# A change to a kernel

A Trainium2 kernel in raw Bass. Each change is traced through the code before it is run; then its result is given, and at the end why.

## The inputs

From the reference program:

~~~python
D_MODEL = 1024
BATCH = 1
SEQ = 512
DEPTH = 2
DEC_BATCH = 8
DEC_SEQ = 8
PAST_LEN = 4096
PAGE_SIZE = 128
N_META = 16
N_MIXERS = 2
SC_WIDTH = 3
CF_WIDTH = 31
D_SC = D_MODEL
D_CF = D_MODEL
N_GROUPS = 4
EXPERTS_PER_GROUP = 8
N_EXPERTS = N_GROUPS * EXPERTS_PER_GROUP
TOP_K = 2
D_EXPERT = D_MODEL // 4
ALPHA = float((2 * DEPTH) ** 0.25)
BETA = float((8 * DEPTH) ** -0.25)
N_A = (DEPTH + 1) // 2
N_B = DEPTH // 2
LN_EPS = 1e-5
kernel_name = "hybrid_shortconv_conformer_hmoe_step"
_drawn_inputs = setup_inputs
def setup_inputs(seed: int = 0) -> dict:
    key = jax.random.key(seed)
    ks = jax.random.split(key, 32)
    f32 = jnp.float32
    nrm = lambda k, shape, s: jax.random.normal(k, shape, f32) * s
    d, F = D_MODEL, D_EXPERT
    return {
        "x_prompt": nrm(ks[0], (BATCH, SEQ, d), 1.0),
        "x_sample": nrm(ks[1], (DEC_BATCH, DEC_SEQ, d), 1.0),
        "state_conv_a": nrm(ks[2], (N_A, DEC_BATCH, SC_WIDTH - 1, D_SC), 1.0),
        "state_conv_b": nrm(ks[3], (N_B, DEC_BATCH, CF_WIDTH - 1, D_CF), 1.0),
        "meta_tokens": nrm(ks[4], (N_META, d), 1.0),
        "sc_w_in": nrm(ks[5], (N_A, d, 3 * D_SC), d ** -0.5),
        "sc_conv_w": nrm(ks[6], (N_A, SC_WIDTH, D_SC), SC_WIDTH ** -0.5),
        "sc_w_out": nrm(ks[7], (N_A, D_SC, d), BETA * D_SC ** -0.5),
        "cf_w_pw1": nrm(ks[8], (N_B, d, 2 * D_CF), d ** -0.5),
        "cf_b_pw1": nrm(ks[9], (N_B, 2 * D_CF), 0.02),
        "cf_conv_w": nrm(ks[10], (N_B, CF_WIDTH, D_CF), CF_WIDTH ** -0.5),
        "cf_conv_b": nrm(ks[11], (N_B, D_CF), 0.02),
        "cf_ln_g": 1.0 + nrm(ks[12], (N_B, D_CF), 0.02),
        "cf_ln_b": nrm(ks[13], (N_B, D_CF), 0.02),
        "cf_w_pw2": nrm(ks[14], (N_B, D_CF, d), BETA * D_CF ** -0.5),
        "cf_b_pw2": nrm(ks[15], (N_B, d), 0.02),
        "ln1_g": 1.0 + nrm(ks[16], (DEPTH, d), 0.02),
        "ln1_b": nrm(ks[17], (DEPTH, d), 0.02),
        "ln2_g": 1.0 + nrm(ks[18], (DEPTH, d), 0.02),
        "ln2_b": nrm(ks[19], (DEPTH, d), 0.02),
        "rt_group_w": nrm(ks[20], (DEPTH, d, N_GROUPS), d ** -0.5),
        "rt_group_b": nrm(ks[21], (DEPTH, N_GROUPS), 0.01),
        "rt_expert_w": nrm(ks[22], (DEPTH, d, N_EXPERTS), d ** -0.5),
        "rt_expert_b": nrm(ks[23], (DEPTH, N_EXPERTS), 0.01),
        "moe_w_gate": nrm(ks[24], (DEPTH, N_EXPERTS, d, F), d ** -0.5),
        "moe_w_up": nrm(ks[25], (DEPTH, N_EXPERTS, d, F), d ** -0.5),
        "moe_w_down": nrm(ks[26], (DEPTH, N_EXPERTS, F, d), BETA * F ** -0.5),
    }
def setup_inputs(seed=0):
    import zlib
    import numpy as np
    out = dict(_drawn_inputs(seed))
    spreads = {}
    factors = {'cf_conv_b': 5.497,
     'cf_ln_g': 17.641,
     'cf_ln_b': 37.373,
     'cf_b_pw2': 16.217,
     'rt_group_b': 114.414,
     'rt_expert_b': 6.693}
    for name, (base, spread) in spreads.items():
        noise = np.random.default_rng([zlib.crc32(name.encode()), seed]).standard_normal(out[name].shape)
        drawn = base * np.exp(spread * noise) if base else spread * noise
        out[name] = __import__('jax').numpy.asarray(drawn.astype(out[name].dtype))
    for name, factor in factors.items():
        out[name] = (out[name] * factor).astype(out[name].dtype)
    return out
~~~

## The kernel

This version passes the check below. Parts that the changes do not touch are left out, as marked.

~~~python
from contextlib import ExitStack
import concourse.bass as bass
from concourse import mybir
ALU = mybir.AluOpType
ACT = mybir.ActivationFunctionType
F32 = mybir.dt.float32
F32R = mybir.dt.float32r
I32 = mybir.dt.int32
U32 = mybir.dt.uint32
BF16 = mybir.dt.bfloat16
AX = mybir.AxisListType.X
P = 128
BANK = 512
ALPHA = 4.0 ** 0.25
LN_EPS = 1e-5
def build_decoder_step(nc, x_prompt, x_sample, state_a, state_b, meta, sc_w_in, sc_conv_w, sc_w_out,
                       cf_w1, cf_b1, cf_conv_w, cf_conv_b, cf_ln_g, cf_ln_b, cf_w2, cf_b2,
                       ln1_g, ln1_b, ln2_g, ln2_b, rg_w, rg_b, re_w, re_b, w_gate, w_up, w_down,
                       y_prompt, y_sample, new_a_prompt, new_b_prompt, new_a_sample, new_b_sample):
    _, SEQ, D = x_prompt.shape
    NS, DS, _ = x_sample.shape
    META = meta.shape[0]
    DEPTH, E, _, F = w_gate.shape
    G = rg_w.shape[2]
    EG = E // G
    KA, KB = sc_conv_w.shape[1], cf_conv_w.shape[1]
    HA, HB = KA - 1, KB - 1
    NP = META + SEQ
    T = NP + NS * DS
    NT = -(-T // P)
    ROWS = [min(P, T - t * P) for t in range(NT)]
    C = D // P
    HALF = T // 2
    PH = NP - HALF
    assert NP > HALF and NP - (NT - 1) * P == META and T % 2 == 0 and HALF <= BANK
    WA = HA + NP
    LA = WA + NS * (HA + DS)
    WB = HB + NP
    LB = WB + NS * (HB + DS)
    SA = HA + NS * HA
    SB = HB + NS * DS
    PAIRS = 2 * T
    XROWS = PAIRS + P
    TILES = (PAIRS - E) // P + E
    TAB = 48
    assert TILES + 2 <= TAB <= P and PAIRS > 2 * P
    T_RANK, T_ROW, T_ROWS, T_EXPERT, T_RAW, T_UPTO, T_LAST = (i * TAB for i in range(7))
    EARLY = 2
    SLOT = 3 * C * F
    SLOTS = 4
    SHARED = SLOTS - 1
    assert E % SLOTS == 0
    WIN_BLOCKS = 2
    PW_BLOCKS = 3
    DH = D // 2
    with ExitStack() as ctx:
        def sb(name, shape, dt=F32):
            return ctx.enter_context(nc.sbuf_tensor(name, shape, dt))
        def sem(name):
            return ctx.enter_context(nc.semaphore(name))
        ps = ctx.enter_context(nc.psum_tensor("ps", [P, 8, BANK], F32))
        B_TURN, B_RANK, B_LOGIT = 6, 4, 5
        B_GU, B_HIDT, B_Y = 0, 1, 2
        DIAGS = 8
        ring = sb("ring", [P, SHARED * SLOT + C * T + DIAGS * P + C * SB])
# ... lines 66 to 75 left out
        KC = C // 2
# ... lines 77 to 82 left out
        NV = KA * C + 2 * C + 3 * C
# ... lines 84 to 119 left out
        PE_CONVS = (1, 4)
        DVE_CONVS = [j for j in range(C) if j not in PE_CONVS]
        glu_of = {j: glu[i % 2] for i, j in enumerate(DVE_CONVS)} | {j: glu[2 + i] for i, j in enumerate(PE_CONVS)}
        CUT = 20
        PLAN_B = [("P", 0), ("P", 1), ("P", 2), ("P", 3), ("C", 1, 0, CUT), ("P", 4), ("P", 5), ("C", 1, CUT, KB),
                  ("P", 6), ("P", 7), ("C", 4, 0, KB)]
        assert C == 8
        NHB = NS * HB // 2
# ... lines 128 to 131 left out
        FK = F // P
        parts = [v[:].rearrange("p k t -> p (k t)") for v in (hT_hi, hT_lo)]
        a_hi, a_lo = [v[:, 0:2 * D].rearrange("p (i n) -> p i n", i=2) for v in parts]
        b_hi, b_lo = [v[:, 2 * D:4 * D].rearrange("p (i n) -> p i n", i=2) for v in parts]
# ... lines 136 to 142 left out
        NB = len(picked)
# ... lines 144 to 147 left out
        KBR = KB * C // 2
        cfrows = [work[0:KBR, P * (1 + i):P * (2 + i)] for i in range(2)]
        harows = work[0:NS * HA, 3 * P:3 * P + D]
        xs = [nc.dram_tensor(f"x_sorted{l}", (XROWS, D), F32).ap() for l in range(DEPTH)]
        ys = [nc.dram_tensor(f"y_sorted{l}", (XROWS, D), F32).ap() for l in range(DEPTH)]
        def sc_tap(k, j): return cvec[:, k * C + j:k * C + j + 1]
        def bias_a(j): return cvec[:, KA * C + j:KA * C + j + 1]
        def bias_g(j): return cvec[:, KA * C + C + j:KA * C + C + j + 1]
        def conv_b(j): return cvec[:, KA * C + 2 * C + j:KA * C + 2 * C + j + 1]
        def cln_g(j): return cvec[:, KA * C + 3 * C + j:KA * C + 3 * C + j + 1]
        def cln_b(j): return cvec[:, KA * C + 4 * C + j:KA * C + 4 * C + j + 1]
        def cf_tap(k, j): return cvec[:, NV + k * C + j:NV + k * C + j + 1]
        h_turn = h[:].rearrange("p t (q k) -> p t k q", k=C)
        def seqs(ap, width):
            return ap.rearrange("p (s w) -> p s w", w=width)
# ... lines 163 to 179 left out
        weights_ready = sem("weights_ready")
# ... lines 181 to 204 left out
        L = range(DEPTH)
# ... lines 206 to 215 left out
        a_hi_ready, a_lo_ready, a_used = [[sem(f"{n}{l}") for l in L] for n in ("a_hi_ready", "a_lo_ready", "a_used")]
        b_hi_ready, b_lo_ready, b_used = [[sem(f"{n}{l}") for l in L] for n in ("b_hi_ready", "b_lo_ready", "b_used")]
# ... lines 218 to 224 left out
        out_stored = sem("out_stored")
        NWIN, NWOUT = C // WIN_BLOCKS, 2
        NPW, NPW2 = -(-C // PW_BLOCKS), 2
        MIX_SLOTS = [NWIN + NWOUT, NPW + NPW2]
        SEQ_MIX = [0, MIX_SLOTS[0] + E]
        SEQ_EXP = [MIX_SLOTS[0], MIX_SLOTS[0] + E + MIX_SLOTS[1]]
        MIX_PLACES = [(0, 1, 2), (1, 2, 0)]
        def place(n):
            layer = 0 if n < SEQ_MIX[1] else 1
            if n >= SEQ_EXP[layer]:
                return (n - SEQ_EXP[layer]) % SLOTS
            return MIX_PLACES[layer][(n - SEQ_MIX[layer]) % 3]
        def prior(n):
            return max((m for m in range(n) if place(m) == place(n)), default=None)
        class Product:
            def __init__(self, index, n, col, pitch, frees):
                self.index, self.n, self.col, self.pitch, self.frees = index, n, col, pitch, frees
        def products(layer):
            out = []
            for j in range(C):
                per = WIN_BLOCKS if layer == 0 else PW_BLOCKS
                nb = min(per, C - j // per * per)
                groups = 3 if layer == 0 else 2
                for r in range(groups):
                    out.append(Product(groups * j + r, SEQ_MIX[layer] + j // per, (r * nb + j % per) * P,
                                       groups * nb * P, r == groups - 1 and j % per == nb - 1))
            return out
        PRODUCTS = [products(0), products(1)]
        SPLITS = [0, 2 * len(PRODUCTS[0])]
        def raw_chunk(p, c):
            w = slot(p.n)[:, 0:C * p.pitch].rearrange("p (k c) -> p k c", k=C)
            return w[:, c * KC:(c + 1) * KC, p.col:p.col + P]
        LAG = 2
        def slot(n):
            return ring[:, place(n) * SLOT:(place(n) + 1) * SLOT]
        ring_chunks = ring[:, 0:SLOTS * SLOT].rearrange("p (s u q n) -> p s u q n", s=SLOTS, u=3, n=2 * F)
        def gu_chunk(place, c):
            return ring_chunks[:, bass.ds(place, 1), 0:2, c, :]
        def down_chunk(place, k):
            return ring_chunks[:, bass.ds(place, 1), 2, 2 * k:2 * k + 2, :]
        def as_chunk(ap):
            return ap.rearrange("p (o q n) -> p o q n", o=1, q=2)
        def rank_of(eng, s):
            r = eng.value_load(tab[0:1, bass.ds(s + T_RANK, 1)], min_val=0, max_val=E - 1)
            return r, r % SLOTS
        def gu_number(s, c):
            return c if isinstance(s, int) and s == 0 else 4 * s - 2 + c
        def last_tile(eng):
            return eng.value_load(tab[0:1, T_LAST:T_LAST + 1], min_val=PAIRS // P - 1, max_val=TILES - 1)
        def tile_before_last(eng):
            return eng.value_load(tab[0:1, T_LAST + 1:T_LAST + 2], min_val=PAIRS // P - 2, max_val=TILES - 2)
        block = ctx.enter_context(nc.Block())
        @block.sync
        def _(sp):
            given = [0] * SLOTS
            def load_mixer(n, pieces):
                for dst, src in pieces:
                    sp.dma_start(dst, src).then_inc(slot_loaded[place(n)], 16)
                    given[place(n)] += 16
            def mixer_pieces(layer, i):
# ... lines 285 to 301 left out
            def load_expert(layer, r, number=None):
# ... lines 303 to 311 left out
                for dst, src in ((s[:, 0:u], w_gate[layer, e1].rearrange("e (p k) f -> p (e k f)", k=C)),
                                 (s[:, u:2 * u], w_up[layer, e1].rearrange("e (p k) f -> p (e k f)", k=C)),
                                 (s[:, 2 * u:3 * u], w_down[layer, e1].rearrange("e (p k) d -> p (e k d)", k=FK))):
                    sp.dma_start(dst, src, **cond).then_inc(slot_loaded[r % SLOTS], 16)
            def pass_on(n):
                sp.wait_ge(slot_loaded[place(n)], given[place(n)])
                sp.sem_inc(weights_ready, 1)
            for layer in L:
                if layer > 0:
                    sp.wait_ge(tab_ready, layer)
                for i in range(MIX_SLOTS[layer] + SLOTS):
                    n = SEQ_MIX[layer] + i
                    if n >= LAG:
                        pass_on(n - LAG)
                    m = prior(n)
                    if i == MIX_SLOTS[layer] + EARLY:
                        sp.wait_ge(tab_ready, layer + 1)
                        sp.wait_ge(x_loaded[layer], 32)
                    if m is not None and place(n) != SHARED:
                        if layer > 0 and m < SEQ_MIX[layer]:
                            at = T_UPTO + m - SEQ_EXP[layer - 1]
                            upto = sp.value_load(tab[0:1, at:at + 1], min_val=0, max_val=TILES)
                            sp.wait_ge(y_done[layer - 1], upto + 1)
                        else:
                            used = sum(MIX_SLOTS[:layer]) + m - SEQ_MIX[layer] + 1
                            sp.wait_ge(mixer_slots_used, used)
                    if n == 1:
                        for t in range(NT):
                            sp.wait_ge(h_loaded[t], 16 if 0 < t < NT - 1 else 32)
                        sp.wait_ge(rows_loaded, 16 * 8)
                    if i < MIX_SLOTS[layer]:
# ... lines 343 to 362 left out
            for t in range(NT):
# ... lines 364 to 366 left out
                r0 = t * P + lo - META
                sp.dma_start(y_prompt[0, r0:r0 + hi - lo, :], h[lo:hi, t, :]).then_inc(out_stored, 16)
                if t == NT - 1:
                    sp.dma_start(y_sample.rearrange("s t d -> (s t) d"), h[META:ROWS[t], t, :]).then_inc(out_stored, 16)
            sp.wait_ge(out_stored, 16 * (NT + 1))
        @block.scalar
        def _(act):
# ... lines 374 to 400 left out
            def load_ln_params(i):
                gp, bp = ((ln1_g, ln1_b), (ln2_g, ln2_b))[i % 2]
                act.dma_start(lnp[:, 0, :], gp[i // 2].partition_broadcast(P)).then_inc(lnp_loaded, 16)
                act.dma_start(lnp[:, 1, :], bp[i // 2].partition_broadcast(P)).then_inc(lnp_loaded, 16)
# ... lines 405 to 408 left out
            def copy_hT(m):
                t, n = m % NT, ROWS[m % NT]
                act.wait_ge(h_turned, m + 1)
                for i in range(1 if m // NT % 2 else 2):
                    src = ps[:, B_TURN + i, :].rearrange("p (k n) -> p k n", n=P)[:, :, 0:n]
                    if m // NT % 2:
                        last = nc.scalar.copy(xT[:, 0:KC, 0:n], src)
                    else:
                        last = nc.scalar.copy(hT_hi[:, i * KC:(i + 1) * KC, t * P:t * P + n], src)
                last.then_inc(hT_act, 1)
            def split_hi(layer, p):
                act.wait_ge(weights_ready, p.n + 1)
                for c in range(2):
                    i = SPLITS[layer] + 2 * p.index + c
                    if i >= 2:
                        act.wait_ge(w_used, i - 1)
                    nc.scalar.copy(w_hi[:, i % 2], raw_chunk(p, c)).then_inc(w_hi_ready, 1)
            def scale_h(t, signal):
                nc.scalar.mul(h[0:ROWS[t], t, :], h[0:ROWS[t], t, :], ALPHA).then_inc(signal, 1)
            def normalise(m):
                t, n = m % NT, ROWS[m % NT]
                act.wait_ge(var_ready, m + 1)
                nc.scalar.activation(sd[0:n, t, 0:1], mv[0:n, t, 1:2], ACT.Sqrt, bias=eps[0:n, 0:1]).then_inc(sd_ready, 1)
                act.wait_ge(rstd_ready, m + 1)
                nc.scalar.activation(h[0:n, t, :], h[0:n, t, :], ACT.Identity, bias=sd[0:n, t, 2:3],
                                     scale=sd[0:n, t, 1:2]).then_inc(ln_applied, 1)
            def state_rows(layer, n):
                act.wait_ge(state_turned, layer + 1)
                if layer == 0:
                    act.wait_ge(pads_stored, 32)
                else:
                    act.wait_ge(hist_turned, 2)
                for i in range(2):
                    last = nc.scalar.copy(stage[0:n, i * DH:(i + 1) * DH], ps[0:n, 4 + i, :])
                last.then_inc(state_act, 1)
                act.wait_ge(state_act, layer + 1)
            def experts(l):
                act.wait_ge(tab_ready, l + 1)
                last, before_last = last_tile(act), tile_before_last(act)
                def load_x(s):
                    row = act.value_load(tab[0:1, bass.ds(s + T_ROW, 1)], min_val=0, max_val=PAIRS)
                    rows = act.value_load(tab[0:1, bass.ds(s + T_ROWS, 1)], min_val=0, max_val=T)
                    act.dma_start(x_rows[0:P // 2], xs[l][bass.ds(row, P // 2), :]).then_inc(x_loaded[l], 16)
                    act.dma_start(x_rows[P // 2:P], xs[l][bass.ds(row + P // 2, P // 2), :],
                                  cond=rows > P // 2).then_inc(x_loaded[l], 16)
                def copy_xT(s):
                    act.wait_ge(x_turned[l], s + 1)
                    nc.scalar.copy(xT_hi.rearrange("p (b k) n -> p b (k n)", b=2),
                                   ps[:, B_TURN:B_TURN + 2, :]).then_inc(xT_act[l], 1)
                def hi_gu(s, used_a, used_b):
                    for c in range(2, 4):
                        if used_b is not None:
                            act.wait_ge(b_used[l], used_b + c - 1)
                        nc.scalar.copy(as_chunk(b_hi[:, c - 2]), gu_chunk(s, c)).then_inc(b_hi_ready[l], 1)
                    for c in range(2):
                        if used_a is not None:
                            act.wait_ge(a_used[l], used_a + c + 1)
                        nc.scalar.copy(as_chunk(a_hi[:, c]), gu_chunk(s, c)).then_inc(a_hi_ready[l], 1)
                def store_y(s, first):
                    row = act.value_load(tab[0:1, bass.ds(s + T_ROW, 1)], min_val=0, max_val=PAIRS)
                    rows = act.value_load(tab[0:1, bass.ds(s + T_ROWS, 1)], min_val=0, max_val=T)
                    act.wait_ge(y_done[l], s + 2)
                    if not first:
                        act.wait_ge(y_stored[l], 32 * s)
                    nc.scalar.copy(y_rows[:, 0:DH], ps[:, B_Y, :]).then_inc(y_act[l], 1)
                    act.wait_ge(y_act[l], s + 1)
                    act.wait_ge(y_dve[l], s + 1)
                    act.dma_start(ys[l][bass.ds(row, P // 2), :], y_rows[0:P // 2]).then_inc(y_stored[l], 16)
                    act.dma_start(ys[l][bass.ds(row + P // 2, P // 2), :], y_rows[P // 2:P],
                                  cond=rows > P // 2).then_inc(y_stored[l], 16)
                def body(s, before, first=False, ends=False):
                    if before is not None:
                        _, slot_down = rank_of(act, before)
                    if not ends:
                        rank, slot_next = rank_of(act, s + 1)
                    if before is not None:
                        act.wait_ge(a_used[l], 4 * s)
                        for k in range(FK):
                            nc.scalar.copy(as_chunk(a_hi[:, k]), down_chunk(slot_down, k)).then_inc(a_hi_ready[l], 1)
                    act.wait_ge(gu_done[l], s + 1)
                    if before is not None:
                        act.wait_ge(hid_done[l], s)
                    nc.scalar.activation(silu_sb, ps[:, B_GU, 0:F], ACT.Silu).then_inc(silu_done[l], 1)
                    copy_xT(s + 1)
                    load_x(s + 2)
                    if not ends:
                        act.wait_ge(weights_ready, rank + (SEQ_EXP[l] + 1))
                        hi_gu(slot_next, 4 * s, 2 * s)
                    if before is not None:
                        store_y(before, first)
                    act.wait_ge(hid_turned[l], s + 1)
                    nc.scalar.copy(hidT_hi, ps[:, B_HIDT, 0:F].rearrange("p (k n) -> p k n", k=FK)).then_inc(hidT_act[l], 1)
                act.wait_ge(scattered, 16 * 2 * NT * (l + 1))
                act.wait_ge(pads_stored, 32)
                load_x(0)
                rank, slot_first = rank_of(act, 0)
                act.wait_ge(weights_ready, rank + (SEQ_EXP[l] + 1))
                hi_gu(slot_first, None, None)
                copy_xT(0)
                load_x(1)
                for t in range(2):
                    scale_h(t, h_scaled)
                body(0, None)
                body(1, 0, first=True)
                with act.Fori(2, last) as s:
                    body(s, s - 1)
                body(last, before_last, ends=True)
                _, slot_down = rank_of(act, last)
                for k in range(FK):
                    act.wait_ge(a_used[l], 4 * last + (k + 1))
                    nc.scalar.copy(as_chunk(a_hi[:, k]), down_chunk(slot_down, k)).then_inc(a_hi_ready[l], 1)
                store_y(last, False)
                for t in range(2, NT):
                    scale_h(t, h_scaled)
                act.wait_ge(x_loaded[l], (last + 3) * 32)
                act.wait_ge(y_stored[l], (last + 1) * 32)
                act.sem_inc(ys_complete, 1)
# ... lines 526 to 528 left out
            nc.scalar.copy(cvec[:], ps[:, 0, 0:NV + KB * C])
            nc.scalar.copy(hist_a[:].rearrange("p c n -> p (c n)"), ps[:, 1, 0:C * NS * HA]).then_inc(rows_act, 1)
            for t in range(NT):
                scale_h(t, h_scaled)
# ... lines 533 to 575 left out
                def load_history(i):
                    act.dma_start(hb_rows, hb_dram[i * NHB:(i + 1) * NHB, :]).then_inc(hist_loaded, 16)
                def read_history(i):
                    act.wait_ge(hist_turned, i + 1)
                    for b in range(2):
                        last = nc.scalar.copy(mixT[:, 4 * b:4 * b + 4, i * NHB:(i + 1) * NHB],
                                              ps[:, 6 + b, 0:4 * NHB].rearrange("p (j n) -> p j n", n=NHB))
                    last.then_inc(hist_read, 1)
                def sigmoid(j):
                    act.wait_ge(g_done, 2 * j + 1)
                    if j >= 2:
                        act.wait_ge(glu_done, j - 1)
                    pair = 2 * ((2 * j) % 3)
                    nc.scalar.activation(sig[j % 2].rearrange("p (a n) -> p a n", a=2), ps[:, pair:pair + 2, 0:HALF],
                                         ACT.Sigmoid, bias=bias_g(j)).then_inc(sig_done, 1)
                def read_conv(i):
                    j = PE_CONVS[i]
                    act.wait_ge(pe_conv_done, i + 1)
                    nc.scalar.activation(mixT[:, j, :].rearrange("p (a n) -> p a n", a=2), ps[:, 6:8, 0:HALF],
                                         ACT.Identity, bias=conv_b(j)).then_inc(pe_conv_read, 1)
# ... lines 596 to 636 left out
        def _(pool):
            done = [0]
            def step(ins):
                done[0] += 1
                ins.then_inc(pool_step, 1)
                pool.wait_ge(pool_step, done[0])
# ... lines 643 to 654 left out
            def split_lo(layer, p):
                for c in range(2):
                    i = SPLITS[layer] + 2 * p.index + c
                    pool.wait_ge(w_hi_ready, i + 1)
                    nc.gpsimd.tensor_tensor(w_lo[:, i % 2], raw_chunk(p, c), w_hi[:, i % 2].bitcast(F32),
                                            ALU.subtract).then_inc(w_lo_ready, 1)
                if p.frees:
                    pool.wait_ge(w_lo_ready, i + 1)
                    pool.sem_inc(mixer_slots_used, 1)
            for layer in L:
                if layer == 1:
                    pool.wait_ge(b2_loaded, 16)
                    for t in range(NT):
                        n = ROWS[t]
                        pool.wait_ge(h_mul, t + 1)
                        nc.gpsimd.tensor_tensor(h[0:n, t, :], h[0:n, t, :], stage[0:n, :], ALU.add).then_inc(h_scaled, 1)
                if layer == 0:
                    for p in PRODUCTS[0]:
                        split_lo(0, p)
                else:
                    made = 0
                    for what in PLAN_B:
# ... lines 677 to 680 left out
                        for k in range(what[2], what[3]):
                            if made >= DIAGS:
                                pool.wait_ge(diag_used, made - DIAGS + 1)
                            nc.gpsimd.tensor_scalar(diag[:, made % DIAGS, :], ident[:], cf_tap(k, what[1]), None,
                                                    ALU.mult).then_inc(diag_ready, 1)
                            made += 1
                pool.wait_ge(pos_ready, layer + 1)
                for t in range(NT):
                    n = ROWS[t]
                    for c in range(2):
                        i = c * NT + t
                        pool.indirect_dma_start(xs[layer][0:PAIRS, :],
                                                bass.IndirectOffsetOnAxis(ap=posi[0:n, i:i + 1], axis=0),
                                                h[0:n, t, :], None).then_inc(scattered, 16)
                pool.wait_ge(tab_ready, layer + 1)
                last = last_tile(pool)
                with pool.Fori(0, last + 1) as s:
                    _, slot_now = rank_of(pool, s)
                    for c in range(2, 4):
                        pool.wait_ge(b_hi_ready[layer], 2 * s + (c - 1))
                        nc.gpsimd.tensor_tensor(as_chunk(b_lo[:, c - 2]), gu_chunk(slot_now, c),
                                                as_chunk(b_hi[:, c - 2]).bitcast(F32), ALU.subtract
                                                ).then_inc(b_lo_ready[layer], 1)
                pool.wait_ge(ys_complete, layer + 1)
                for t in range(NT):
                    n = ROWS[t]
                    if t >= NB:
                        pool.wait_ge(combined, layer * NT + t - NB + 1)
                    for c in range(2):
                        i = c * NT + t
# ... lines 711 to 714 left out
        def _(pe):
            pe.wait_ge(consts_made, 3)
            pe.wait_ge(zeros_made, 1)
            def turn_h(m):
                t, n = m % NT, ROWS[m % NT]
                if m >= 1:
                    pe.wait_ge(hT_act, m)
                    pe.wait_ge(hT_dve, m)
                for k in range(C):
                    last = nc.tensor.transpose(ps[:, B_TURN + k // 4, (k % 4) * P:(k % 4) * P + n],
                                               h_turn[0:n, t, k, :], ident[0:n, 0:n])
                last.then_inc(h_turned, 1)
# ... lines 727 to 744 left out
            def project(layer, t):
                n = ROWS[t]
                n0 = SEQ_MIX[layer] + MIX_SLOTS[layer] - 2
                if t >= 2:
                    pe.wait_ge(z_done, 2 * NT * layer + 2 * (t - 1))
                for half in range(2):
                    w = slot(n0 + half)[:, 0:C * DH].rearrange("p (j n) -> p j n", j=C)
                    pe.wait_ge(weights_ready, n0 + half + 1)
                    for j in range(C):
                        last = nc.tensor.matmul(ps[0:n, 2 * (t % 2) + half, :], mixT[:, j, t * P:t * P + n],
                                                w[:, j, :], start=(j == 0), stop=(j == C - 1))
                    last.then_inc(proj_done, 1)
            def route(layer, t):
                n = ROWS[t]
                m = NT * (2 * layer + 1) + t
                pe.wait_ge(hT_act, m + 1)
                pe.wait_ge(hT_dve, m + 1)
                w = G + E
                for k in range(C):
                    last = nc.tensor.matmul(ps[0:n, B_LOGIT, t * w:(t + 1) * w], xT[:, k, 0:n],
                                            rw[:, layer, k, :], start=(k == 0), stop=(k == C - 1))
                last.then_inc(logits_done, 1)
            def mixer_tail(layer):
# ... lines 768 to 778 left out
                route(layer, NT - 1)
            def rank(layer):
                pe.wait_ge(picks_ready, layer + 1)
                for t in range(NT):
# ... lines 783 to 794 left out
            def experts(l):
                pe.wait_ge(tab_ready, l + 1)
                last = last_tile(pe)
                def turn_x(s):
                    pe.wait_ge(x_loaded[l], (s + 1) * 32)
                    xv = x_rows.rearrange("p (q k) -> p k q", k=C)
                    for k in range(C):
                        last = nc.tensor.transpose(ps[:, B_TURN + k // 4, (k % 4) * P:(k % 4 + 1) * P],
                                                   xv[:, k, :], ident[:])
                        if k == 0 and isinstance(s, int) and s == 0:
                            last.then_inc(y_done[l], 1)
                    last.then_inc(x_turned[l], 1)
                def in_parts(out, x, w, first, last, columns):
                    (x_hi, x_lo), (hi, lo) = x, w
                    for i, (xp, wp) in enumerate(((x_hi, hi), (x_hi, lo), (x_lo, hi))):
                        ins = nc.tensor.matmul(out, xp, columns(wp), start=(first and i == 0), stop=(last and i == 2))
                    return ins
                def gate_up(s, peeled):
                    pe.wait_ge(xT_act[l], s + 1)
                    pe.wait_ge(xT_dve[l], s + 1)
                    if not (peeled and s == 0):
                        pe.wait_ge(hid_done[l], s)
                    for c in range(C // 2):
                        if c < 2:
                            pe.wait_ge(a_lo_ready[l], gu_number(s, c) + 1)
                            w, used = (a_hi[:, c], a_lo[:, c]), a_used[l]
                        else:
                            pe.wait_ge(b_lo_ready[l], 2 * s + (c - 1))
                            w, used = (b_hi[:, c - 2], b_lo[:, c - 2]), b_used[l]
                        for i in range(2):
                            k = 2 * c + i
                            ins = in_parts(ps[:, B_GU, :], (xT_hi[:, k, :], xT_lo[:, k, :]), w, k == 0, k == C - 1,
                                           lambda v: v.rearrange("p (u i f) -> p u i f", u=2, i=2)[:, :, i, :])
                        ins.then_inc(used, 1)
                    pe.wait_ge(b_used[l], 2 * s + 2)
                    pe.sem_inc(gu_done[l], 1)
                def down(s, number, first):
                    pe.wait_ge(hidT_ready[l], s + 1)
                    if not first:
                        pe.wait_ge(y_act[l], s)
                        pe.wait_ge(y_dve[l], s)
                    for k in range(FK):
                        pe.wait_ge(a_lo_ready[l], number + (k + 1))
                        for half in range(2):
                            ins = in_parts(ps[:, B_Y + half, :], (hidT_hi[:, k, :], hidT_lo[:, k, :]),
                                           (a_hi[:, k], a_lo[:, k]), k == 0, k == FK - 1,
                                           lambda v: v[:, half * DH:(half + 1) * DH])
                        ins.then_inc(a_used[l], 1)
                    pe.wait_ge(a_used[l], number + 2)
                    pe.sem_inc(y_done[l], 1)
                def turn_hid(s):
                    pe.wait_ge(hid_done[l], s + 1)
                    hv = hid.rearrange("p (q k) -> p k q", k=FK)
                    for k in range(FK):
                        last = nc.tensor.transpose(ps[:, B_HIDT, k * P:(k + 1) * P], hv[:, k, :], ident[:])
                    last.then_inc(hid_turned[l], 1)
                def body(s, peeled):
                    gate_up(s, peeled)
                    turn_x(s + 1)
                    if not (peeled and s == 0):
                        down(s - 1, 4 * s, peeled)
                    turn_hid(s)
# ... lines 857 to 863 left out
            for t in range(NT):
                pe.wait_ge(h_loaded[t], 16 if 0 < t < NT - 1 else 32)
                turn_h(t)
            pe.wait_ge(rows_loaded, 16 * 8)
# ... lines 868 to 898 left out
            def turn_history(i):
                pe.wait_ge(hist_loaded, 16 * (i + 1))
                if i:
                    pe.wait_ge(hist_read, i)
                for j in range(C):
                    last = nc.tensor.transpose(ps[:, 6 + j // 4, (j % 4) * NHB:(j % 4 + 1) * NHB],
                                               hb_rows[:, j * P:(j + 1) * P], ident[0:NHB, 0:NHB])
                last.then_inc(hist_turned, 1)
# ... lines 907 to 972 left out
        def _(dve):
            done = [0]
            def step(ins):
                done[0] += 1
                ins.then_inc(step_s, 1)
                dve.wait_ge(step_s, done[0])
# ... lines 979 to 997 left out
            def ln_stats(m):
                t, n = m % NT, ROWS[m % NT]
                for i in range(2):
                    ins = nc.vector.bn_stats(bn[0:n, t, i, :], h[0:n, t, i * DH:(i + 1) * DH])
                step(ins)
                nc.vector.bn_aggr(mv[0:n, t, :], bn[0:n, t].rearrange("p a b -> p (a b)")).then_inc(var_ready, 1)
            def ln_rstd(m):
                t, n = m % NT, ROWS[m % NT]
                dve.wait_ge(sd_ready, m + 1)
                step(nc.vector.reciprocal(sd[0:n, t, 1:2], sd[0:n, t, 0:1]))
                nc.vector.tensor_scalar(sd[0:n, t, 2:3], mv[0:n, t, 0:1], sd[0:n, t, 1:2], -1.0, ALU.mult,
                                        ALU.mult).then_inc(rstd_ready, 1)
            def ln_gain(m):
                t, n = m % NT, ROWS[m % NT]
                dve.wait_ge(ln_applied, m + 1)
                dve.wait_ge(lnp_loaded, 32 * (m // NT + 1))
                nc.vector.tensor_tensor(h[0:n, t, :], h[0:n, t, :], lnp[0:n, 0, :], ALU.mult).then_inc(ln_gained, 1)
            def ln_bias(m):
                t, n = m % NT, ROWS[m % NT]
                dve.wait_ge(ln_gained, m + 1)
                nc.vector.tensor_tensor(h[0:n, t, :], h[0:n, t, :], lnp[0:n, 1, :], ALU.add).then_inc(ln_done, 1)
            def read_logits(layer, t):
                n, w = ROWS[t], G + E
                dve.wait_ge(logits_done, NT * layer + t + 1)
                dve.wait_ge(router_loaded, 16 * 4 * DEPTH)
                nc.vector.tensor_tensor(logit[0:n, t, :], ps[0:n, B_LOGIT, t * w:(t + 1) * w],
                                        rb[0:n, layer, :], ALU.add).then_inc(logits_read, 1)
# ... lines 1025 to 1045 left out
            def over(ap, n):
                return ap.unsqueeze(2).to_broadcast([P, NT, n])
            def route(layer):
# ... lines 1049 to 1094 left out
                H = E // 2
# ... lines 1096 to 1136 left out
                if layer > 0:
                    dve.wait_ge(weights_ready, SEQ_MIX[layer] + 2)
                for i in range(2):
                    nc.vector.tensor_scalar(tab[:, T_LAST + i:T_LAST + i + 1], incl[0:1, 1, E - 1:E], float(i + 1), None,
# ... lines 1141 to 1143 left out
            def experts(l):
                dve.wait_ge(tab_ready, l + 1)
                last, before_last = last_tile(dve), tile_before_last(dve)
                def copy_xT(s):
                    dve.wait_ge(xT_act[l], s + 1)
                    nc.vector.tensor_tensor(xT_lo.rearrange("p (b k) n -> p b (k n)", b=2), ps[:, B_TURN:B_TURN + 2, :],
                                            xT_hi.rearrange("p (b k) n -> p b (k n)", b=2).bitcast(F32),
                                            ALU.subtract).then_inc(xT_dve[l], 1)
                def lo(i, number, chunk):
                    dve.wait_ge(a_hi_ready[l], number + 1)
                    nc.vector.tensor_tensor(as_chunk(a_lo[:, i]), chunk, as_chunk(a_hi[:, i]).bitcast(F32),
                                            ALU.subtract).then_inc(a_lo_ready[l], 1)
                def copy_y(s, first):
                    dve.wait_ge(y_done[l], s + 2)
                    if not first:
                        dve.wait_ge(y_stored[l], 32 * s)
                    nc.vector.tensor_copy(y_rows[:, DH:D], ps[:, B_Y + 1, :]).then_inc(y_dve[l], 1)
                def body(s, before, first=False, ends=False):
                    if before is not None:
                        _, slot_down = rank_of(dve, before)
                    if not ends:
                        _, slot_next = rank_of(dve, s + 1)
                    if before is not None:
                        for k in range(FK):
                            lo(k, 4 * s + k, down_chunk(slot_down, k))
                    dve.wait_ge(silu_done[l], s + 1)
                    if before is not None:
                        dve.wait_ge(hid_turned[l], s)
                    nc.vector.tensor_tensor(hid, silu_sb, ps[:, B_GU, F:2 * F], ALU.mult).then_inc(hid_done[l], 1)
                    copy_xT(s + 1)
                    if not ends:
                        for c in range(2):
                            lo(c, 4 * s + (2 + c), gu_chunk(slot_next, c))
                    if before is not None:
                        copy_y(before, first)
                    dve.wait_ge(hidT_act[l], s + 1)
                    nc.vector.tensor_tensor(hidT_lo, ps[:, B_HIDT, 0:F].rearrange("p (k n) -> p k n", k=FK),
                                            hidT_hi.bitcast(F32), ALU.subtract).then_inc(hidT_ready[l], 1)
                _, slot_first = rank_of(dve, 0)
                for c in range(2):
                    lo(c, c, gu_chunk(slot_first, c))
                copy_xT(0)
                body(0, None)
                body(1, 0, first=True)
                with dve.Fori(2, last) as s:
                    body(s, s - 1)
                body(last, before_last, ends=True)
# ... lines 1191 to 1318 left out
_INS = ['x_prompt', 'x_sample', 'state_conv_a', 'state_conv_b', 'meta_tokens', 'sc_w_in', 'sc_conv_w', 'sc_w_out',
# ... lines 1320 to 1322 left out
def kernel(**inputs):
# ... lines 1324 to 1329 left out
    for name in _INS:
        a = _np.ascontiguousarray(inputs[name])
        arrays[f"in_{name}_dram"] = a
        args.append(nc.dram_tensor(f"in_{name}_dram", a.shape, _mybir.dt.from_np(a.dtype), kind="ExternalInput").ap())
# ... lines 1334 to 1336 left out
    for i, shape in enumerate(outs):
        args.append(nc.dram_tensor(f"out_{i}_dram", shape, _mybir.dt.float32, kind="ExternalOutput").ap())
# ... lines 1339 to 1342 left out
~~~

## The check

Each version is built for the chip and then run in the instruction-level simulator with its race detector on. The run must end, and the outputs must be finite and agree with the reference within bounds. A version can fail by a data race, a semaphore race, a deadlock, NaN or inf, wrong values, a read of memory that it has not written, or a refusal by the build. The simulator fills memory that was never written with NaN and refuses most reads of bytes that still belong to an earlier tile. The race detector takes semaphore waits and drains, with what follows from them, as order. Queue order serves between TensorE's matmuls and transposes, except in the row-tile case below; on another engine it does not order a compute instruction's write after an earlier compute instruction's read, whatever the distance. It also counts as data races, when nothing orders them, two engines on one PSUM bank and 32-partition quadrant, reads included; two matmuls from different row tiles of one tiling mode into one bank and quadrant; and two Pool instructions in which different Q7 cores both read or both write the same 16 partitions, the cores being counted from each operand's start partition. A wait on an engine's compute instruction covers its earlier compute instructions. Most reads of SBUF or PSUM bytes last written under another tensor's name are refused, padding included.

## Change 1, to the kernel above

~~~diff
--- before.py
+++ after.py
@@ -45,7 +45,7 @@
     TAB = 48
     assert TILES + 2 <= TAB <= P and PAIRS > 2 * P
     T_RANK, T_ROW, T_ROWS, T_EXPERT, T_RAW, T_UPTO, T_LAST = (i * TAB for i in range(7))
-    EARLY = 2
+    EARLY = 1
     SLOT = 3 * C * F
     SLOTS = 4
     SHARED = SLOTS - 1
@@ -228,12 +228,11 @@
         MIX_SLOTS = [NWIN + NWOUT, NPW + NPW2]
         SEQ_MIX = [0, MIX_SLOTS[0] + E]
         SEQ_EXP = [MIX_SLOTS[0], MIX_SLOTS[0] + E + MIX_SLOTS[1]]
-        MIX_PLACES = [(0, 1, 2), (1, 2, 0)]
         def place(n):
             layer = 0 if n < SEQ_MIX[1] else 1
             if n >= SEQ_EXP[layer]:
                 return (n - SEQ_EXP[layer]) % SLOTS
-            return MIX_PLACES[layer][(n - SEQ_MIX[layer]) % 3]
+            return (n - SEQ_MIX[layer]) % SHARED
         def prior(n):
             return max((m for m in range(n) if place(m) == place(n)), default=None)
         class Product:
@@ -257,18 +256,19 @@
         LAG = 2
         def slot(n):
             return ring[:, place(n) * SLOT:(place(n) + 1) * SLOT]
+        ring_gu = ring[:, 0:SLOTS * SLOT].rearrange("p (s u c k f) -> p s u c k f", s=SLOTS, u=3, c=C // 2, k=2)
         ring_chunks = ring[:, 0:SLOTS * SLOT].rearrange("p (s u q n) -> p s u q n", s=SLOTS, u=3, n=2 * F)
         def gu_chunk(place, c):
-            return ring_chunks[:, bass.ds(place, 1), 0:2, c, :]
+            return ring_gu[:, bass.ds(place, 1), 0:2, c, :, :]
         def down_chunk(place, k):
             return ring_chunks[:, bass.ds(place, 1), 2, 2 * k:2 * k + 2, :]
-        def as_chunk(ap):
+        def as_gu(ap):
+            return ap.rearrange("p (o k u f) -> p o u k f", o=1, u=2, k=2)
+        def as_down(ap):
             return ap.rearrange("p (o q n) -> p o q n", o=1, q=2)
         def rank_of(eng, s):
             r = eng.value_load(tab[0:1, bass.ds(s + T_RANK, 1)], min_val=0, max_val=E - 1)
             return r, r % SLOTS
-        def gu_number(s, c):
-            return c if isinstance(s, int) and s == 0 else 4 * s - 2 + c
         def last_tile(eng):
             return eng.value_load(tab[0:1, T_LAST:T_LAST + 1], min_val=PAIRS // P - 1, max_val=TILES - 1)
         def tile_before_last(eng):
@@ -326,6 +326,7 @@
                     m = prior(n)
                     if i == MIX_SLOTS[layer] + EARLY:
                         sp.wait_ge(tab_ready, layer + 1)
+                    if i == MIX_SLOTS[layer] + 2:
                         sp.wait_ge(x_loaded[layer], 32)
                     if m is not None and place(n) != SHARED:
                         if layer > 0 and m < SEQ_MIX[layer]:
@@ -455,15 +456,9 @@
                     act.wait_ge(x_turned[l], s + 1)
                     nc.scalar.copy(xT_hi.rearrange("p (b k) n -> p b (k n)", b=2),
                                    ps[:, B_TURN:B_TURN + 2, :]).then_inc(xT_act[l], 1)
-                def hi_gu(s, used_a, used_b):
-                    for c in range(2, 4):
-                        if used_b is not None:
-                            act.wait_ge(b_used[l], used_b + c - 1)
-                        nc.scalar.copy(as_chunk(b_hi[:, c - 2]), gu_chunk(s, c)).then_inc(b_hi_ready[l], 1)
-                    for c in range(2):
-                        if used_a is not None:
-                            act.wait_ge(a_used[l], used_a + c + 1)
-                        nc.scalar.copy(as_chunk(a_hi[:, c]), gu_chunk(s, c)).then_inc(a_hi_ready[l], 1)
+                def hi(buffer, chunk, signal):
+                    view = as_gu if len(chunk.shape) == 5 else as_down
+                    nc.scalar.copy(view(buffer), chunk).then_inc(signal[l], 1)
                 def store_y(s, first):
                     row = act.value_load(tab[0:1, bass.ds(s + T_ROW, 1)], min_val=0, max_val=PAIRS)
                     rows = act.value_load(tab[0:1, bass.ds(s + T_ROWS, 1)], min_val=0, max_val=T)
@@ -481,19 +476,24 @@
                         _, slot_down = rank_of(act, before)
                     if not ends:
                         rank, slot_next = rank_of(act, s + 1)
-                    if before is not None:
-                        act.wait_ge(a_used[l], 4 * s)
-                        for k in range(FK):
-                            nc.scalar.copy(as_chunk(a_hi[:, k]), down_chunk(slot_down, k)).then_inc(a_hi_ready[l], 1)
+                        act.wait_ge(weights_ready, rank + (SEQ_EXP[l] + 1))
+                    for i in range(2):
+                        if not ends:
+                            act.wait_ge(b_used[l], 2 * s + (i + 1))
+                            hi(b_hi[:, i], gu_chunk(slot_next, i), b_hi_ready)
+                        if before is not None:
+                            act.wait_ge(a_used[l], 4 * before + (i + 3))
+                            hi(a_hi[:, i], down_chunk(slot_down, i), a_hi_ready)
+                    copy_xT(s + 1)
                     act.wait_ge(gu_done[l], s + 1)
                     if before is not None:
                         act.wait_ge(hid_done[l], s)
                     nc.scalar.activation(silu_sb, ps[:, B_GU, 0:F], ACT.Silu).then_inc(silu_done[l], 1)
-                    copy_xT(s + 1)
                     load_x(s + 2)
                     if not ends:
-                        act.wait_ge(weights_ready, rank + (SEQ_EXP[l] + 1))
-                        hi_gu(slot_next, 4 * s, 2 * s)
+                        for i in range(2):
+                            act.wait_ge(a_used[l], 4 * s + (i + 1))
+                            hi(a_hi[:, i], gu_chunk(slot_next, 2 + i), a_hi_ready)
                     if before is not None:
                         store_y(before, first)
                     act.wait_ge(hid_turned[l], s + 1)
@@ -503,7 +503,10 @@
                 load_x(0)
                 rank, slot_first = rank_of(act, 0)
                 act.wait_ge(weights_ready, rank + (SEQ_EXP[l] + 1))
-                hi_gu(slot_first, None, None)
+                for i in range(2):
+                    hi(b_hi[:, i], gu_chunk(slot_first, i), b_hi_ready)
+                for i in range(2):
+                    hi(a_hi[:, i], gu_chunk(slot_first, 2 + i), a_hi_ready)
                 copy_xT(0)
                 load_x(1)
                 for t in range(2):
@@ -516,7 +519,7 @@
                 _, slot_down = rank_of(act, last)
                 for k in range(FK):
                     act.wait_ge(a_used[l], 4 * last + (k + 1))
-                    nc.scalar.copy(as_chunk(a_hi[:, k]), down_chunk(slot_down, k)).then_inc(a_hi_ready[l], 1)
+                    hi(a_hi[:, k], down_chunk(slot_down, k), a_hi_ready)
                 store_y(last, False)
                 for t in range(2, NT):
                     scale_h(t, h_scaled)
@@ -696,11 +699,10 @@
                 last = last_tile(pool)
                 with pool.Fori(0, last + 1) as s:
                     _, slot_now = rank_of(pool, s)
-                    for c in range(2, 4):
-                        pool.wait_ge(b_hi_ready[layer], 2 * s + (c - 1))
-                        nc.gpsimd.tensor_tensor(as_chunk(b_lo[:, c - 2]), gu_chunk(slot_now, c),
-                                                as_chunk(b_hi[:, c - 2]).bitcast(F32), ALU.subtract
-                                                ).then_inc(b_lo_ready[layer], 1)
+                    for i in range(2):
+                        pool.wait_ge(b_hi_ready[layer], 2 * s + (i + 1))
+                        nc.gpsimd.tensor_tensor(as_gu(b_lo[:, i]), gu_chunk(slot_now, i), as_gu(b_hi[:, i]).bitcast(F32),
+                                                ALU.subtract).then_inc(b_lo_ready[layer], 1)
                 pool.wait_ge(ys_complete, layer + 1)
                 for t in range(NT):
                     n = ROWS[t]
@@ -816,17 +818,17 @@
                         pe.wait_ge(hid_done[l], s)
                     for c in range(C // 2):
                         if c < 2:
-                            pe.wait_ge(a_lo_ready[l], gu_number(s, c) + 1)
-                            w, used = (a_hi[:, c], a_lo[:, c]), a_used[l]
+                            pe.wait_ge(b_lo_ready[l], 2 * s + (c + 1))
+                            w, used = (b_hi[:, c], b_lo[:, c]), b_used[l]
                         else:
-                            pe.wait_ge(b_lo_ready[l], 2 * s + (c - 1))
-                            w, used = (b_hi[:, c - 2], b_lo[:, c - 2]), b_used[l]
+                            pe.wait_ge(a_lo_ready[l], c - 1 if peeled and s == 0 else 4 * s + (c - 3))
+                            w, used = (a_hi[:, c - 2], a_lo[:, c - 2]), a_used[l]
                         for i in range(2):
                             k = 2 * c + i
                             ins = in_parts(ps[:, B_GU, :], (xT_hi[:, k, :], xT_lo[:, k, :]), w, k == 0, k == C - 1,
-                                           lambda v: v.rearrange("p (u i f) -> p u i f", u=2, i=2)[:, :, i, :])
+                                           lambda v: v[:, i * 2 * F:(i + 1) * 2 * F])
                         ins.then_inc(used, 1)
-                    pe.wait_ge(b_used[l], 2 * s + 2)
+                    pe.wait_ge(a_used[l], 2 if peeled and s == 0 else 4 * s)
                     pe.sem_inc(gu_done[l], 1)
                 def down(s, number, first):
                     pe.wait_ge(hidT_ready[l], s + 1)
@@ -1151,7 +1153,8 @@
                                             ALU.subtract).then_inc(xT_dve[l], 1)
                 def lo(i, number, chunk):
                     dve.wait_ge(a_hi_ready[l], number + 1)
-                    nc.vector.tensor_tensor(as_chunk(a_lo[:, i]), chunk, as_chunk(a_hi[:, i]).bitcast(F32),
+                    view = as_gu if len(chunk.shape) == 5 else as_down
+                    nc.vector.tensor_tensor(view(a_lo[:, i]), chunk, view(a_hi[:, i]).bitcast(F32),
                                             ALU.subtract).then_inc(a_lo_ready[l], 1)
                 def copy_y(s, first):
                     dve.wait_ge(y_done[l], s + 2)
@@ -1173,7 +1176,7 @@
                     copy_xT(s + 1)
                     if not ends:
                         for c in range(2):
-                            lo(c, 4 * s + (2 + c), gu_chunk(slot_next, c))
+                            lo(c, 4 * s + (2 + c), gu_chunk(slot_next, 2 + c))
                     if before is not None:
                         copy_y(before, first)
                     dve.wait_ge(hidT_act[l], s + 1)
@@ -1181,7 +1184,7 @@
                                             hidT_hi.bitcast(F32), ALU.subtract).then_inc(hidT_ready[l], 1)
                 _, slot_first = rank_of(dve, 0)
                 for c in range(2):
-                    lo(c, c, gu_chunk(slot_first, c))
+                    lo(c, c, gu_chunk(slot_first, 2 + c))
                 copy_xT(0)
                 body(0, None)
                 body(1, 0, first=True)
~~~

### Trace

1. The diff, in order.
 - `EARLY` goes from 2 to 1, which moves the `tab_ready` wait in the sync loop.
 - `MIX_PLACES` is removed; layer 1's mixer slots sit at `(n - SEQ_MIX[layer]) % SHARED`.
 - `ring_gu`, `as_gu` and `as_down` are added, and `gu_number` goes.
 - The `x_loaded` wait stays at `MIX_SLOTS + 2`.
 - ScalarE: `hi_gu` becomes `hi`. Chunks 0 and 1 of gate/up go to `b_hi`, 2 and 3 to `a_hi`; `copy_xT` moves ahead of the Silu and the weights wait moves up.
 - Pool: `b_lo` comes from chunks 0 and 1.
 - TensorE: `gate_up` takes `b` then `a`, and the final wait is on `a_used`.
 - VectorE: `lo` picks a view, and takes chunks `2 + c`.

2. Constants. NP = 528, T = 592, NT = 5, C = 8, F = 256, E = 32. `MIX_SLOTS = [6, 5]`, `SEQ_MIX = [0, 38]`, `SEQ_EXP = [6, 43]`, `LAG = 2`, `SHARED = 3`. SLOT = 6144 elements.

3. Layout. `ring_gu` splits a slot as u=3, c=4, k=2, f=256, which is 6144. `as_gu` stores a 1024-element buffer as (k, u, f). TensorE reads `v[:, i * 2 * F:(i + 1) * 2 * F]`, which is k = i with gate then up, 512 columns, one bank. With `k = 2 * c + i` the row block matches `xT_hi[:, k, :]`. `down_chunk` has 4 dimensions and the gate/up chunk 5, so `len(chunk.shape) == 5` selects correctly provided `bass.ds(place, 1)` keeps its dimension, as `o=1` already supposed. Values agree.

4. Operand rank. Does the gate/up operand exceed the pattern limit? Free dimensions are 1, 2, 2, 256, and the unit one carries no step. The Trainium skill names three 3-D patterns for the two-tensor form; three non-unit dimensions are left. Whether the builder drops the unit dimension is not shown, so a small refusal risk remains.

5. `a` counters. Tile 0's gate_up raises `a_used` to 2; tile 1's to 4; `down(0)` to 6; tile 2's to 8. So after gate_up(s), s ≥ 1, the count is 4s, matching `2 if peeled and s == 0 else 4 * s`. Numbers of `a_lo`: 0, 1 for tile 0, 2, 3 for tile 1, 4, 5 for down(0), 6, 7 for tile 2. gate_up(2), c = 2 waits for 4·2 − 1 = 7, number 6. It closes. ScalarE in body(1) waits `a_used` ≥ 4·0 + 3 = 3 before overwriting `a_hi[:, 0]`: tile 1's chunk 2 is then consumed. For the next gate/up it waits 4s + 1 = 5, after down(0)'s first chunk. For s = 0 it waits 1 and 2. The `a_lo` buffer follows through `a_hi_ready`.

6. `b` counters. Each tile raises `b_used` by 2. body(s) waits 2s + 1 and 2s + 2 before writing tile s + 1's halves; Pool waits `b_hi_ready` ≥ 2s + 1, 2s + 2. TensorE's reading of `b_hi` and `b_lo` for a chunk precedes its `b_used` increment. Pool's read of the old `b_hi` precedes `b_lo_ready`, which gate_up awaits. This part closes.

7. Moved `copy_xT(s + 1)`. It waits `x_turned` ≥ s + 2; turn_x(s + 1) follows gate_up(s) on TensorE, and matmuls complete in program order, so `xT_hi` is free. VectorE's earlier read of `xT_hi` raises `xT_dve` ≥ s + 1, which gate_up(s) awaited. turn_x(s + 1) needs `load_x(s + 1)`, issued in the previous body or before the loop. No cycle appears here.

8. Earlier weights wait. body(s) now needs rank r + 1's weights before down(s − 1) is split. Loading up to r + 2 needs rank r − 2 finished, whose last tile is at most s − 2, and that down was fed by body(s − 1). The remaining expert loop is partly left out, but nothing printed closes a cycle.

9. Mixer places, layer 0. n = 0..5 sit at 0, 1, 2, 0, 1, 2 as before. At n = 6, `prior` is 3 and `used` is 4, a product slot. At n = 7, `pass_on(5)` runs first, making `weights_ready` 6, then the `tab_ready` wait and `prior` 4 with `used` 5. TensorE's `project(0, t)` needs `n0 + half + 1` = 5 and 6, both given. Layer 0 proceeds, and the earlier table wait at n = 7 is behind that `pass_on`.

10. Mixer places, layer 1. Formerly n = 38..42 sat at 1, 2, 0, 1, 2. Now they sit at 0, 1, 2, 0, 1. n = 38, 39, 40 have priors 34, 35, 36, layer 0's experts of the same places; each waits its own `T_UPTO` entry. n = 41 has prior 38, `used` = 6 + 0 + 1 = 7; n = 42 has prior 39, `used` = 8. Both are product slots freed by `split_lo` on Pool. They load.

11. n = 43, expert rank 0, place 0. Previously its prior was 40, `used` 9, the last product slot. Now the prior is 41, and `used` = 6 + (41 − 38) + 1 = 10. Slot 41 is the first output-projection slot: `n0 = SEQ_MIX[layer] + MIX_SLOTS[layer] - 2` = 41. Product frees in layer 1 come at j = 2, 5 and 7, giving 9 in all. Count 10 must come from the release of slot 41.

12. Is slot 41 released before the sync queue needs it? At n = 43 that queue executes `pass_on(41)`, so `weights_ready` is 42, then blocks in `sp.wait_ge(mixer_slots_used, 10)`. `pass_on(42)` comes only at the start of n = 44. `project(1, 0)` runs half 0 with `weights_ready` ≥ 42, then half 1 with `pe.wait_ge(weights_ready, n0 + half + 1)`, that is 43. TensorE stops there on tile 0. Tiles 1 to 4 still have to read slot 41 in half 0, after that wait.

13. Could a left-out line break it? `mixer_tail` is partly left out, so the increment for slot 41 is unseen. A release that protects the slot must follow tile 4's half 0, behind tile 0's half 1 in program order. An increment before that would free a slot still being read. The passing layout fits this: slot 41 was first awaited at n = 44, after `pass_on(42)`. The printed loop has no other `pass_on` between n = 42's and n = 43's waits except possibly in the load lines left out, and extra ones would break the `weights_ready` numbering.

14. Weighing. The layout and both buffers' counters close. The cycle is sync queue at n = 43 (needs 10 releases) against TensorE at project(1, 0) half 1 (needs 43 weights). It does not depend on timing. The forecast is a hang in layer 1's output projection; the operand rank is the lesser risk of an earlier refusal.

Verdict before the run: it deadlocks (chance of passing: 6 in 100).

### Result

The version deadlocked.

~~~text
DeadlockException: Deadlock detected!
simulate(): machine quiescent with 58 timeline(s) still parked — deadlock:
  core 0 I-2286: parked on SemWait { wait: SyncWait { sync_type: semaphore, id: 161, ant_name: Some("var_ready"), wait_mode: sem_ge_imm, wait_value: Some(11), wait_reg: None }, receive_overhead_ns: 8 }
  core 0 I-3673: parked on SemWait { wait: SyncWait { sync_type: semaphore, id: 175, ant_name: Some("pos_ready"), wait_mode: sem_ge_imm, wait_value: Some(2), wait_reg: None }, receive_overhead_ns: 8 }
  core 0 I-535: parked on SemWait { wait: SyncWait { sync_type: semaphore, id: 131, ant_name: Some("mixer_slots_used"), wait_mode: sem_ge_imm, wait_value: Some(10), wait_reg: None }, receive_overhead_ns: 0 }
[cut]
~~~

## Trying a fix

Steps 10 to 13 found this fault. The message shows the sync queue parked on `mixer_slots_used` 10, slot 41's release awaited at n = 43; the `var_ready` 11 and `pos_ready` 2 waits belong to layer 1's unfinished work, likely behind the projection. The cut message names no weights wait.

~~~diff
--- before.py
+++ after.py
@@ -233,5 +233,5 @@
             if n >= SEQ_EXP[layer]:
                 return (n - SEQ_EXP[layer]) % SLOTS
-            return (n - SEQ_MIX[layer]) % SHARED
+            return (n - SEQ_MIX[layer] + layer) % SHARED
         def prior(n):
             return max((m for m in range(n) if place(m) == place(n)), default=None)
~~~

Layer 1's mixer slots sit at 1, 2, 0, 1, 2, so n = 43 has prior 40 and waits for 9, the last product release, which needs only `weights_ready` 41. Count 10 is awaited at n = 44, after `pass_on(42)` supplies 43. Layer 0 keeps its places. The expert counters close by the trace. What remains is a race in the new expert order or in left-out lines that use `EARLY`, which the deadlock could have hidden; passing is likely. Chance of passing: 88 in 100.

The patched version deadlocked.

~~~text
DeadlockException: Deadlock detected!
simulate(): machine quiescent with 17 timeline(s) still parked — deadlock:
  Core 0: SP waits for PE, PE waits for DVE, DVE waits for ACT, ACT waits for SP.
  The program has branches, so an instruction said to be still to come may never run.
  Core 0: SP is stuck at I-490 (DMACopy, kernel.py:282): y_done0 (Sem212) is 30 and must be >= 31. PE I-5629 (EventSemaphore, just before kernel.py:851) adds 1 on each pass of its loop, and PE is stuck in that loop at I-5613; 1 more instruction would add to it.
  Core 0: PE is stuck at I-5613 (Matmult, kernel.py:812): a_lo_ready0 (Sem202) is 120 and must be >= 121. DVE I-8043 (TensorTensor, kernel.py:1157) adds 1 on each pass of its loop, and DVE is stuck in that loop at I-10201; 7 more instructions would add to it.
  Core 0: DVE is s
~~~

### A second try, on top of the first

The first cause was right, but its patch opened a new cycle at the layer boundary. The SP lines show `y_done0` 30, needing 31. n = 38 now sits at place 1 with prior 35, rank 29, and waits for `down(29)`. PE lacks `a_lo_ready0` 121, that `down`'s first chunk. The message is cut at DVE, but body(30) on ScalarE first waits for tile 31's weights; if these are rank 31's, that is `weights_ready` 38, from `pass_on(37)` at n = 39. The moved weights wait therefore needs n = 38 at place 0, prior 34, covered by `pass_on(36)`. A repair must also keep 41 and 42 off place 0. Places 0, 1, 2, 1, 2 do both: n = 41, 42 and 43 have priors 39, 40 and 38 and wait for 8, 9 and 7, all product releases.

~~~diff
--- before.py
+++ after.py
@@ -233,5 +233,5 @@
             if n >= SEQ_EXP[layer]:
                 return (n - SEQ_EXP[layer]) % SLOTS
-            return (n - SEQ_MIX[layer] + layer) % SHARED
+            return ((0, 1, 2, 0, 1, 2), (0, 1, 2, 1, 2))[layer][n - SEQ_MIX[layer]]
         def prior(n):
             return max((m for m in range(n) if place(m) == place(n)), default=None)
~~~

n = 38 regains the place with which the unpatched change crossed into layer 1. Counts 8, 9 and 7 need `weights_ready` 40, 41 and 39, each already given when awaited. Counts 10 and 11 come up at n = 44 and 45, after `pass_on(42)`, as in the passing kernel. Layer 0 keeps its places. The remaining risk is a race, or a left-out line in layer 1 tied to the old places or to `EARLY`; it weighs little. Chance of passing: 88 in 100.

The patched version passed the check.

The run confirms that layer 1 now gets through both the expert boundary and the output projection; the patched version was not run on a chip. The patch cures the fault and adds no wait. It gives up the plain modulo, and slots 41 and 42 wait for 8 and 9, where the change had 7 and 8. "A repair must also keep 41 and 42 off place 0" holds only while `pass_on` stays where it is; handing slot 42 over before n = 43's wait is another place to mend.

## Why change 1 failed

The rule comes from the code: a wait must not precede the hand-over its release needs. The sync queue hands slots over `LAG` trips late and then waits in the same program order, so every release that it awaits must be possible with the slots already passed on.

Before the change two things protected these lines. The old `(1, 2, 0)` gave n = 43 the product slot 40 as its prior. ScalarE also copied the down chunks of tile s - 1 before it waited for the weights of tile s + 1, so n = 38 could sit at place 1.

The first try showed the second rule: with the weights wait moved up, a tile's down needs the weights of the tile two further on. The first mixer slot of layer 1 may then replace rank 28, but not rank 29.

A chip would hang too: the Trainium skill on debugging hangs names unsatisfiable semaphore waits.

The trace in hindsight. Steps 11 and 12 decided it, and the first run bears them out.

Step 13 rested on the left-out lines of `mixer_tail`; the parked wait for 10 agrees with its inference that the release follows the last reader. Step 8 weighed the earlier weights wait against priors four ranks back. Those are the change's own places at the layer boundary as well, so the step is true of them; the first try moved n = 38 to a prior three ranks back and met the cycle.

The doubt of step 4 about operand rank is settled for the build, since the program reached the simulator; the patched version keeps those views and passes the check. A chip run of them: not run.

To carry over. When ring places of staged weights are reassigned, or a wait for weights is moved up, recompute `prior(n)` at every boundary and check that each release waited for can happen with only the hand-overs already issued, here those up to `n - LAG`.
